# A change to a kernel

A Trainium2 kernel in Tile. Each change is traced through the code before it is run; then its result is given, and at the end why.

## The inputs

From the reference program:

~~~python
D_MODEL = 1024
BATCH = 1
SEQ = 256
DEPTH = 1
ATTN_HEAD_DIM = 128
ATTN_HEADS = D_MODEL // ATTN_HEAD_DIM
D_ATTN = ATTN_HEADS * ATTN_HEAD_DIM
MOBA_BLOCK = 256
MOBA_TOPK = 3
MOBA_QCHUNK = 8
SSM_HEAD_DIM = 64
D_SSM = D_MODEL
SSM_HEADS = D_SSM // SSM_HEAD_DIM
SSM_GROUPS = 2
SSM_STATE = 128
SSM_CONV = 4
SSM_CHUNK = 256
D_XBC = D_SSM + 2 * SSM_GROUPS * SSM_STATE
D_MIX = D_ATTN + D_SSM
D_IN = 3 * D_ATTN + D_SSM + D_XBC + SSM_HEADS
D_FF = ((8 * D_MODEL // 3) + 255) // 256 * 256
FFN_CONV = 3
N_MOD = 6
EPS = 1e-6
DT_MIN = 1e-3
DT_MAX = 1e-1
kernel_name = "hybrid_ssd_moba_convffn_adaln"
_drawn_inputs = setup_inputs
def setup_inputs(seed: int = 0) -> dict:
    key = jax.random.key(seed)
    ks = jax.random.split(key, 24)
    f32 = jnp.float32
    def nrm(k, shape, s):
        return jax.random.normal(k, shape, f32) * s
    def gain(k, shape):
        return 1.0 + 0.02 * jax.random.normal(k, shape, f32)
    dt0 = jnp.exp(jax.random.uniform(ks[10], (DEPTH, SSM_HEADS), f32)
                  * (math.log(DT_MAX) - math.log(DT_MIN)) + math.log(DT_MIN))
    return {
        "x": jax.random.normal(ks[0], (BATCH, SEQ, D_MODEL), f32),
        "c": jax.random.normal(ks[1], (BATCH, D_MODEL), f32),
        "w_ada": nrm(ks[2], (DEPTH, D_MODEL, N_MOD * D_MODEL), 0.5 * D_MODEL ** -0.5),
        "b_ada": nrm(ks[3], (DEPTH, N_MOD * D_MODEL), 0.02),
        "norm1_g": gain(ks[4], (DEPTH, D_MODEL)),
        "w_in": nrm(ks[5], (DEPTH, D_MODEL, D_IN), D_MODEL ** -0.5),
        "q_norm_g": gain(ks[6], (DEPTH, ATTN_HEAD_DIM)),
        "k_norm_g": gain(ks[7], (DEPTH, ATTN_HEAD_DIM)),
        "conv_ssm_w": nrm(ks[8], (DEPTH, SSM_CONV, D_XBC), SSM_CONV ** -0.5),
        "conv_ssm_b": nrm(ks[9], (DEPTH, D_XBC), 0.02),
        "dt_bias": dt0 + jnp.log(-jnp.expm1(-dt0)),
        "a_log": jnp.log(jax.random.uniform(ks[11], (DEPTH, SSM_HEADS), f32, minval=1.0, maxval=16.0)),
        "d_skip": gain(ks[12], (DEPTH, SSM_HEADS)),
        "ssm_norm_g": gain(ks[13], (DEPTH, D_SSM)),
        "attn_norm_g": gain(ks[14], (DEPTH, D_ATTN)),
        "w_out": nrm(ks[15], (DEPTH, D_MIX, D_MODEL), D_MIX ** -0.5),
        "norm2_g": gain(ks[16], (DEPTH, D_MODEL)),
        "w_up": nrm(ks[17], (DEPTH, D_MODEL, 2 * D_FF), D_MODEL ** -0.5),
        "conv_ffn_w": nrm(ks[18], (DEPTH, FFN_CONV, 2 * D_FF), FFN_CONV ** -0.5),
        "conv_ffn_b": nrm(ks[19], (DEPTH, 2 * D_FF), 0.02),
        "w_down": nrm(ks[20], (DEPTH, D_FF, D_MODEL), D_FF ** -0.5),
    }
def setup_inputs(seed=0):
    import zlib
    import numpy as np
    out = dict(_drawn_inputs(seed))
    spreads = {}
    factors = {'norm1_g': 8.0,
     'q_norm_g': 8.0,
     'k_norm_g': 8.0,
     'conv_ssm_b': 22.701,
     'd_skip': 64.0,
     'ssm_norm_g': 24.23,
     'attn_norm_g': 25.277,
     'norm2_g': 8.0,
     'conv_ffn_b': 8.0}
    for name, (base, spread) in spreads.items():
        noise = np.random.default_rng([zlib.crc32(name.encode()), seed]).standard_normal(out[name].shape)
        drawn = base * np.exp(spread * noise) if base else spread * noise
        out[name] = __import__('jax').numpy.asarray(drawn.astype(out[name].dtype))
    for name, factor in factors.items():
        out[name] = (out[name] * factor).astype(out[name].dtype)
    return out
~~~

## The kernel

This version passes the check below.

~~~python
from contextlib import ExitStack
import concourse.bass as bass
import concourse.tile as tile
from concourse import mybir
from concourse.masks import make_identity
from concourse._compat import with_exitstack
F32 = mybir.dt.float32
F32R = mybir.dt.float32r
AF = mybir.ActivationFunctionType
OP = mybir.AluOpType
AX = mybir.AxisListType
S = 256
D = 1024
KT = D // 128
NH = 8
SH = 16
D_FF = 2816
NF = D_FF // 128
EPS = 1e-6
LAG = 2
NEG = -1.0e30
SCALE = 128.0 ** -0.5
N_VEC = 48 + 8 + 12 * 4 + 12 + 8 * 2 + 8 + 8 + 44 * 3 + 44 + 1 + 2
V_BADA = 0
V_N1 = 48
V_N2 = 56
V_CW = 64
V_CB = 112
V_DSK = 124
V_SNG = 132
V_ANG = 140
V_FW = 148
V_FB = 280
V_QG = 324
V_KG = 325
V_DTB = 326
V_ALL = 327
@with_exitstack
def mixer_ffn(ctx: ExitStack, tc: tile.TileContext, xT_d, c_d, vec_d, alog_d, ada_d,
              win1_d, winz_d, winq_d, wout_d, wup_d, wdn_d, out_d):
    nc = tc.nc
    sb = ctx.enter_context(tc.tile_pool(name="sb", bufs=1))
    ps = ctx.enter_context(tc.tile_pool(name="ps", bufs=1, space=bass.MemoryType.PSUM))
    dr = ctx.enter_context(tc.tile_pool(name="dr", bufs=1, space=bass.MemoryType.DRAM))
    act, dve, pool, pe, sp = nc.scalar, nc.vector, nc.gpsimd, nc.tensor, nc.sync
    def T(shape, name, dt=F32, tag=None):
        return sb.tile(shape, dt, name=name, tag=tag or name)
    class Ring:
        def __init__(self, n, shape, name, dt=F32, tiles=None, tag=None):
            self.t = tiles or [T(shape, f"{name}{i}", dt, tag=f"{tag or name}{i}") for i in range(n)]
            self.i = -1
        def __call__(self):
            self.i += 1
            return self.t[self.i % len(self.t)]
    bank = [ps.tile([128, 512], F32, name=f"bank{i}") for i in range(8)]
    RAW, HL, ADA, LA = 5, 6, 3, 3
    raw_r = Ring(RAW, [128, 1024], "raw")
    hi_r = Ring(HL, [128, 1024], "whi", F32R)
    lo_r = Ring(HL, [128, 1024], "wlo", F32R)
    ada_r = Ring(ADA, [128, 1024], "ada")
    chunks = []
    for kt in range(KT):
        chunks.append((win1_d[kt, :, 0:1024], 1024))
        chunks.append((win1_d[kt, :, 1024:1936], 912))
    chunks += [(winz_d[i], 1024) for i in range(5)]
    chunks += [(winq_d[i], 1024) for i in range(24)]
    chunks += [(wout_d[i], 1024) for i in range(16)]
    for i in range(NF + LAG):
        if i < NF:
            chunks.append((wup_d[i], 1024))
            chunks.append((wup_d[NF + i], 1024))
        if i >= LAG:
            chunks.append((wdn_d[i - LAG], 1024))
    NCHUNK = len(chunks)
    items = []
    for kt in range(KT):
        items += [("a", 2 * kt), ("a", 2 * kt + 1), ("w", 2 * kt), ("w", 2 * kt + 1)]
    na = 16
    for i in range(16, NCHUNK):
        items.append(("w", i))
        if 23 <= i and na < 40 or i >= 72 and i % 3 == 0 and na < 48:
            items.append(("a", na))
            na += 1
    st = {"item": 0, "split": 0, "get": 0, "afree": 0}
    raws, adas, ready = {}, {}, {}
    def advance():
        while st["item"] < len(items):
            kind, i = items[st["item"]]
            if kind == "w":
                if i >= st["split"] + RAW:
                    return
                ap, n = chunks[i]
                t = raw_r()
                sp.dma_start(t[:, :n], ap)
                raws[i] = (t, n)
            else:
                if i >= st["afree"] + ADA:
                    return
                t = ada_r()
                sp.dma_start(t, ada_d[i])
                adas[i] = t
            st["item"] += 1
    def split():
        i = st["split"]
        t, w = raws.pop(i)
        hi, lo = hi_r(), lo_r()
        act.activation(hi[:, :w], t[:, :w], AF.Copy)
        dve.tensor_tensor(lo[:, :w], t[:, :w], hi[:, :w].bitcast(F32), op=OP.subtract)
        ready[i] = (hi, lo)
        st["split"] += 1
        advance()
    def prep(la=LA):
        while st["split"] < min(st["get"] + 1 + la, NCHUNK):
            split()
    def get(la=LA):
        prep(la)
        i = st["get"]
        st["get"] += 1
        return ready.pop(i)
    cb = T([128, 1024], "cb")
    vec = T([128, V_ALL], "vec")
    alog = T([128, SH], "alog")
    xT = T([128, KT, S], "xT")
    sp.dma_start(cb, bass.AP(tensor=c_d.tensor, offset=c_d.offset, ap=[[0, 128], [1, D]]))
    act.dma_start(vec, vec_d)
    act.dma_start(alog, bass.AP(tensor=alog_d.tensor, offset=alog_d.offset, ap=[[0, 128], [1, SH]]))
    sp.dma_start(xT[:, 0:4], xT_d[:, 0:4])
    sp.dma_start(xT[:, 4:8], xT_d[:, 4:8])
    advance()
    epsc = T([128, 1], "epsc")
    pool.memset(epsc, EPS)
    ident = T([128, 128], "ident")
    make_identity(nc, ident)
    ones = T([128, 128], "ones")
    pool.memset(ones, 1.0)
    tri = T([128, 384], "tri")
    pool.memset(tri, 1.0)
    for o in (0, 256):
        pool.affine_select(out=tri[:, o:o + 128], in_=tri[:, o:o + 128], compare_op=OP.is_ge, fill=0.0,
                           base=0, pattern=[[1, 128]], channel_multiplier=-1)
    mask = T([128, 128], "mask")
    pool.memset(mask, 0.0)
    pool.affine_select(out=mask, in_=mask, compare_op=OP.is_ge, fill=NEG, base=0,
                       pattern=[[-1, 128]], channel_multiplier=1)
    mod = T([128, 48], "mod")
    junk = T([128, 1024], "junk", mybir.dt.bfloat16)
    sc = cb
    act.activation(sc, cb, AF.Silu)
    warm = T([128, 1], "warm")
    act.activation(warm, epsc, AF.Sqrt)
    def ada_dve(i):
        t = adas.pop(i)
        dve.scalar_tensor_tensor(junk, t, 1.0, sc, op0=OP.mult, op1=OP.mult, accum_out=mod[:, i:i + 1])
        st["afree"] = i + 1
        advance()
    def ada_mul(i):
        pool.tensor_tensor(adas[i], adas[i], sc, op=OP.mult)
    def ada_sum(i):
        t = adas.pop(i)
        act.activation(t, t, AF.Copy, accum_out=mod[:, i:i + 1])
        st["afree"] = i + 1
        advance()
    def ada_bias(a, b):
        dve.tensor_tensor(mod[:, a:b], mod[:, a:b], vec[:, V_BADA + a:V_BADA + b], op=OP.add)
    hbuf = Ring(3, [128, S], "hbuf")
    hhi = T([128, KT, S], "hhi", F32R)
    hlo = T([128, KT, S], "hlo", F32R)
    sq_r = Ring(3, [128, S], "sq")
    rt = Ring(2, [128, 4], "rt")
    rb = T([128, S], "rb")
    acc = T([128, S], "accs")
    def rms_sum(parts, n, pb):
        for t in range(2):
            for i, p in enumerate(parts):
                pe.matmul(pb[:, t:t + 1], p[:, t * 128:(t + 1) * 128], ones[:, 0:1],
                          start=(i == 0), stop=(i == len(parts) - 1))
        r = rt()
        act.activation(r[:, 0:2], pb[:, 0:2], AF.Sqrt, bias=epsc, scale=1.0 / n)
        dve.reciprocal(r[:, 2:4], r[:, 0:2])
        return r
    def rms_rows(r, pb, out_sb):
        for t in range(2):
            pe.transpose(pb[:, 256 + t * 128:384 + t * 128], r[:, 2 + t:3 + t].to_broadcast([128, 128]), ident)
        dve.tensor_copy(out_sb, pb[:, 256:512])
    def square_add(i, src, dst, last):
        s = sq_r()
        act.activation(s, src, AF.Square)
        if i == 0:
            pool.tensor_scalar(dst, s, 1.0, None, op0=OP.mult)
        elif i < last:
            pool.tensor_tensor(dst, dst, s, op=OP.add)
        return s
    sq8 = T([128, KT, S], "sq8", tag="big_x")
    for kt in range(KT):
        if kt % 2:
            act.activation(sq8[:, kt], xT[:, kt], AF.Square)
        else:
            dve.tensor_tensor(sq8[:, kt], xT[:, kt], xT[:, kt], op=OP.mult)
    rms_rows(rms_sum([sq8[:, kt] for kt in range(KT)], D, bank[7]), bank[7], rb)
    def h_tile(kt, g, shift, eng):
        xr = hbuf()
        eng.tensor_tensor(xr, xT[:, kt], rb, op=OP.mult)
        h = hbuf()
        dve.tensor_scalar(h, xr, g, shift, op0=OP.mult, op1=OP.add)
        act.activation(hhi[:, kt], h, AF.Copy)
        dve.tensor_tensor(hlo[:, kt], h, hhi[:, kt].bitcast(F32), op=OP.subtract)
    def mm3(out, w, h, start, stop):
        pe.matmul(out, w[0], h[0], start=start, stop=False, skip_group_check=True)
        pe.matmul(out, w[1], h[0], start=False, stop=False, skip_group_check=True)
        pe.matmul(out, w[0], h[1], start=False, stop=stop, skip_group_check=True)
    def sl(w, c):
        return w[0][:, c], w[1][:, c]
    def blk(k):
        return slice(k * 128, k * 128 + 128)
    gcol = T([128, 16], "gcol")
    def half(b, i):
        return bank[b][:, i * 256:i * 256 + 256]
    def s1_acc(i):
        return half(i // 2, i % 2)
    off = {i: (0, i * 128) for i in range(8)}
    off.update({i: (1, (i - 8) * 128) for i in range(8, 12)})
    off.update({13: (1, 512), 14: (1, 640), 15: (1, 768), 12: (1, 896)})
    first = list(range(12)) + [13, 12, 14, 15]
    final = list(range(8)) + [14, 15, 13, 12, 8, 9, 10, 11]
    for kt in range(KT):
        if kt == 0:
            ada_dve(0)
        else:
            ada_sum(2 * kt)
        ada_dve(2 * kt + 1)
        ada_bias(2 * kt, 2 * kt + 2)
        dve.scalar_tensor_tensor(gcol[:, kt:kt + 1], mod[:, 2 * kt:2 * kt + 1], 1.0,
                                 vec[:, V_N1 + kt:V_N1 + kt + 1], op0=OP.add, op1=OP.mult)
        h_tile(kt, gcol[:, kt:kt + 1], mod[:, 2 * kt + 1:2 * kt + 2], pool if kt else dve)
        if kt < KT - 1:
            ada_mul(2 * kt + 2)
        ws = [get(0), get(0)]
        for i in (first if kt == 0 else final):
            c, o = off[i]
            m = 16 if i == 12 else 128
            mm3(s1_acc(i)[:m], sl(ws[c], slice(o, o + m)), (hhi[:, kt], hlo[:, kt]),
                start=(kt == 0 and i in (0, 2, 4, 6, 8, 10, 13, 14)), stop=(kt == KT - 1))
    zs = T([128, 8, S], "zs", tag="big_z")
    xsT = T([128, 8, S], "xsT", tag="big_x")
    xdt = T([128, 2, 1024], "xdt", tag="big_xdt")
    bcT = T([128, 4, S], "bcT")
    cv_r = Ring(4, [128, S], "cv")
    dts = T([16, S], "dts")
    dtc = T([128, 2, SH], "dtc")
    tmp = [T([128, 2, SH], f"tmp{i}") for i in range(5)]
    da = T([128, 2, SH], "da")
    acum = T([128, 2, SH], "acum")
    nacum = T([128, 2, SH], "nacum")
    acT = T([16, S], "acT")
    acd = dr.tile([16, S], F32, name="acd")
    cbm = T([128, 2, 384], "cbm")
    m_r = Ring(4, [128, 384], "m")
    rssm = T([128, 2, S], "rssm")
    accg = [T([128, S], "accg0"), T([128, S], "accg1")]
    qk_r = Ring(3, [128, 512], "qk")
    qT = T([128, NH, S], "qT", tag="big_qT")
    kT = T([128, NH, S], "kT", tag="big_kT")
    vS = T([128, 2, 1024], "vS", tag="big_v")
    ssq = T([128, 4, 8], "ssq")
    rqk = T([128, 4, 8], "rqk")
    gqk = T([128, 1], "gqk")
    pT_r = Ring(3, [128, 384], "pT")
    sm_r = Ring(3, [128, 8], "sm")
    X = {}
    def silu_z(i, src):
        act.activation(zs[:, i], src, AF.Silu)
    def after_s1():
        silu_z(1, s1_acc(14))
        silu_z(2, s1_acc(15))
        silu_z(0, s1_acc(13))
        act.activation(dts, s1_acc(12)[:16], AF.Identity, bias=vec[:16, V_DTB:V_DTB + 1])
    def conv(i):
        src = s1_acc(i)
        a = cv_r()
        w = V_CW + 4 * i
        act.activation(a, src, AF.Identity, bias=vec[:, V_CB + i:V_CB + i + 1], scale=vec[:, w + 3:w + 4])
        for s in (1, 2, 3):
            dve.scalar_tensor_tensor(a[:, s:], src[:, :S - s], vec[:, w + 3 - s:w + 4 - s], a[:, s:],
                                     op0=OP.mult, op1=OP.add)
        act.activation(xsT[:, i] if i < 8 else bcT[:, i - 8], a, AF.Silu)
    def dt_a():
        pb = bank[4]
        for t in range(2):
            pe.transpose(pb[:, t * 16:t * 16 + 16], dts[:, blk(t)], ident[:16, :16])
        x, u, y, z, w = tmp
        dve.tensor_copy(x, pb[:, 0:32].rearrange("p (t h) -> p t h", t=2))
        dve.tensor_scalar(u, x, -1.0, None, op0=OP.mult)
        dve.tensor_tensor(u, u, x, op=OP.min)
        act.activation(y, u, AF.Exp)
        act.activation(alog, alog, AF.Exp)
    def dt_b():
        x, u, y, z, w = tmp
        dve.tensor_scalar(z, y, 2.0, None, op0=OP.add)
        dve.reciprocal(z, z)
        dve.tensor_tensor(z, z, y, op=OP.mult)
        dve.tensor_tensor(w, z, z, op=OP.mult)
        dve.tensor_scalar(y, w, 1.0 / 15, 1.0 / 13, op0=OP.mult, op1=OP.add)
        for n in (11, 9, 7, 5, 3, 1):
            dve.tensor_tensor(y, y, w, op=OP.mult)
            dve.tensor_scalar(y, y, 1.0 / n, None, op0=OP.add)
        dve.tensor_tensor(y, y, z, op=OP.mult)
        dve.tensor_scalar(x, x, 0.0, None, op0=OP.max)
        dve.scalar_tensor_tensor(dtc, y, 2.0, x, op0=OP.mult, op1=OP.add)
        dve.scalar_tensor_tensor(da, dtc, -1.0, alog[:, None, :].to_broadcast([128, 2, SH]),
                                 op0=OP.mult, op1=OP.mult)
    def dt_c():
        pb = bank[4]
        pe.matmul(pb[:, 64:80], tri[:, 0:128], da[:, 0], start=True, stop=True)
        pe.matmul(pb[:, 80:96], tri[:, 128:256], da[:, 0], start=True, stop=False)
        pe.matmul(pb[:, 80:96], tri[:, 256:384], da[:, 1], start=False, stop=True)
        dve.tensor_copy(acum, pb[:, 64:96].rearrange("p (t h) -> p t h", t=2))
        dve.tensor_scalar(nacum, acum, -1.0, None, op0=OP.mult)
    def dt_d():
        pb = bank[4]
        for t in range(2):
            pe.transpose(pb[:16, 128 + t * 128:256 + t * 128], acum[:, t], ident)
        act.activation(acT, pb[:16, 128:384], AF.Copy)
        act.dma_start(acd, acT)
    def c_dot_b(g):
        pb = bank[0]
        pe.matmul(pb[:, 0:256], bcT[:, g, 0:128], bcT[:, 2 + g], start=True, stop=True)
        pe.matmul(pb[:, 256:384], bcT[:, g, 128:256], bcT[:, 2 + g, 128:256], start=True, stop=True)
        dve.tensor_tensor(cbm[:, g], pb[:, 0:384], tri, op=OP.mult)
    def x_by_token(t, hf):
        pb = bank[t]
        for i in range(4):
            pe.transpose(pb[:, blk(i)], xsT[:, hf * 4 + i, blk(t)], ident)
        dve.tensor_tensor(xdt[:, t, hf * 512:(hf + 1) * 512].rearrange("p (h c) -> p h c", c=64),
                          pb.rearrange("p (h c) -> p h c", c=64),
                          dtc[:, t, hf * 8:hf * 8 + 8].unsqueeze(2).to_broadcast([128, 8, 64]), op=OP.mult)
    def ab_load(h):
        if h == 0:
            X["ab"] = Ring(4, [128, S], "ab", tag="cv")
        if h < SH:
            X["ab", h] = X["ab"]()
            sp.dma_start(X["ab", h], acd[h:h + 1, :].to_broadcast([128, S]))
    def decay(h):
        ab = X.pop(("ab", h))
        m = m_r()
        dve.tensor_scalar(m[:, 0:256], ab, nacum[:, 0, h:h + 1], 0.0, op0=OP.add, op1=OP.min)
        dve.tensor_scalar(m[:, 256:384], ab[:, 128:256], nacum[:, 1, h:h + 1], 0.0, op0=OP.add, op1=OP.min)
        act.activation(m, m, AF.Exp)
        pool.tensor_tensor(m, m, cbm[:, h // 8], op=OP.mult)
        ab_load(h + 4)
        X["m", h] = m
    def ssd_y(i):
        pb = bank[2 + i % 2]
        for j in range(2):
            h = 2 * i + j
            m = X.pop(("m", h))
            o = pb[64 * j:64 * j + 64]
            hs = slice(h * 64, h * 64 + 64)
            pe.matmul(o[:, 0:256], xdt[:, 0, hs], m[:, 0:256], start=True, stop=False, skip_group_check=True)
            pe.matmul(o[:, 128:256], xdt[:, 1, hs], m[:, 256:384], start=False, stop=True, skip_group_check=True)
        dve.scalar_tensor_tensor(xsT[:, i], xsT[:, i], vec[:, V_DSK + i:V_DSK + i + 1], pb[:, 0:256],
                                 op0=OP.mult, op1=OP.add)
        dve.tensor_tensor(xsT[:, i], xsT[:, i], zs[:, i], op=OP.mult)
        square_add(i % 4, xsT[:, i], accg[i // 4], 4)
    def ssm_sum(g):
        X["rs", g] = rms_sum([accg[g]], 512, bank[g])
    def ssm_rows(g):
        rms_rows(X.pop(("rs", g)), bank[g], rssm[:, g])
    def ssm_alloc():
        X["yhi"] = T([128, 8, S], "yhi", F32R, tag="big_z")
        X["ylo"] = T([128, 8, S], "ylo", F32R, tag="big_xdt")
    def scaled(src, g, r, hi, lo):
        y = hbuf()
        dve.scalar_tensor_tensor(y, src, g, r, op0=OP.mult, op1=OP.mult)
        act.activation(hi, y, AF.Copy)
        dve.tensor_tensor(lo, y, hi.bitcast(F32), op=OP.subtract)
    def ssm_out(i):
        scaled(xsT[:, i], vec[:, V_SNG + i:V_SNG + i + 1], rssm[:, i // 4], X["yhi"][:, i], X["ylo"][:, i])
    def v_evac(hf, bs):
        for t in range(2):
            act.activation(vS[:, t, hf * 512:(hf + 1) * 512], bs[t], AF.Copy)
    def qk_evac(m, hf, t, b):
        c = 2 * m + t
        x = qk_r()
        act.activation(x, b, AF.Copy)
        for i in range(4):
            j = sq_r()
            act.activation(j[:, 0:128], x[:, blk(i)], AF.Square, accum_out=ssq[:, c, hf * 4 + i:hf * 4 + i + 1])
        X["qk", m, hf, t] = x
    def qk_scale(m, hf, t):
        c = 2 * m + t
        hs = slice(hf * 4, hf * 4 + 4)
        rr = rqk[:, c, hs]
        act.activation(rr, ssq[:, c, hs], AF.Sqrt, bias=epsc, scale=1.0 / 128)
        dve.reciprocal(rr, rr)
        if m == 0:
            dve.tensor_scalar(rr, rr, SCALE, None, op0=OP.mult)
        else:
            x = X["qk", m, hf, t]
            x3 = x.rearrange("p (h d) -> p h d", d=128)
            dve.tensor_tensor(x3, x3, rr.unsqueeze(2).to_broadcast([128, 4, 128]), op=OP.mult)
    def qk_trans(m, hf, t):
        x = X.pop(("qk", m, hf, t))
        pb = bank[t]
        for i in range(4):
            pe.transpose(pb[:, blk(i)], x[:, blk(i)], ident)
        dst = (qT, kT)[m][:, hf * 4:hf * 4 + 4, blk(t)]
        src = pb.rearrange("p (h c) -> p h c", c=128)
        if m == 0:
            act.activation(dst, src, AF.Copy)
        else:
            act.activation(dst, src, AF.Copy, scale=gqk)
    def attn_alloc():
        X["p"] = Ring(4, [128, 384], "p", tag="m")
        X["yat"] = T([128, 8, S], "yat", tag="big_x")
    def scores(h):
        pb = bank[h % 2]
        pe.matmul(pb[:, 0:128], qT[:, h, 0:128], kT[:, h, 0:128], start=True, stop=True)
        pe.matmul(pb[:, 128:384], qT[:, h, 128:256], kT[:, h], start=True, stop=True)
        p = X["p"]()
        s = sm_r()
        r0, r1 = rqk[:, 0, h:h + 1], rqk[:, 1, h:h + 1]
        dve.scalar_tensor_tensor(p[:, 0:128], pb[:, 0:128], r0, mask, op0=OP.mult, op1=OP.add)
        dve.tensor_scalar(p[:, 128:256], pb[:, 128:256], r1, None, op0=OP.mult)
        dve.scalar_tensor_tensor(p[:, 256:384], pb[:, 256:384], r1, mask, op0=OP.mult, op1=OP.add)
        dve.tensor_reduce(s[:, 0:1], p[:, 0:128], axis=AX.X, op=OP.max, negate=True)
        act.activation(p[:, 0:128], p[:, 0:128], AF.Exp, bias=s[:, 0:1], accum_out=s[:, 2:3])
        dve.tensor_reduce(s[:, 1:2], p[:, 128:384], axis=AX.X, op=OP.max, negate=True)
        act.activation(p[:, 128:384], p[:, 128:384], AF.Exp, bias=s[:, 1:2], accum_out=s[:, 3:4])
        X["p", h] = p, s
    def softmax(h):
        p, s = X["p", h]
        dve.reciprocal(s[:, 4:6], s[:, 2:4])
        dve.tensor_scalar(p[:, 0:128], p[:, 0:128], s[:, 4:5], None, op0=OP.mult)
        dve.tensor_scalar(p[:, 128:384], p[:, 128:384], s[:, 5:6], None, op0=OP.mult)
    def ptrans(h):
        p, _ = X.pop(("p", h))
        pb = bank[2]
        for i in range(3):
            pe.transpose(pb[:, blk(i)], p[:, blk(i)], ident)
        pt = pT_r()
        act.activation(pt, pb[:, 0:384], AF.Copy)
        X["pt", h] = pt
    def pv(h):
        pt = X.pop(("pt", h))
        pb = bank[3]
        pe.matmul(pb[:, 0:256], vS[:, 0, blk(h)], pt[:, 0:256], start=True, stop=False, skip_group_check=True)
        pe.matmul(pb[:, 128:256], vS[:, 1, blk(h)], pt[:, 256:384], start=False, stop=True, skip_group_check=True)
        yat = X["yat"]
        act.activation(yat[:, h], pb[:, 0:256], AF.Copy)
        square_add(h, yat[:, h], acc, 8)
    def attn_sum():
        X["ra"] = rms_sum([acc], D, bank[0])
    def attn_rows():
        rms_rows(X.pop("ra"), bank[0], rb)
        X["ahi"] = T([128, 8, S], "ahi", F32R, tag="big_qT")
        X["alo"] = T([128, 8, S], "alo", F32R, tag="big_kT")
    def attn_out(i):
        scaled(X["yat"][:, i], vec[:, V_ANG + i:V_ANG + i + 1], rb, X["ahi"][:, i], X["alo"][:, i])
    at = {}
    def put(u, f, *a):
        at.setdefault(u, []).append((f, a))
    put(0, after_s1)
    put(0, conv, 8)
    put(0, conv, 9)
    put(1, conv, 10)
    put(1, conv, 11)
    put(1, dt_a)
    put(2, dt_b)
    put(3, dt_c)
    put(4, dt_d)
    for i in range(8):
        put(2 + i, conv, i)
    put(4, c_dot_b, 0)
    put(5, c_dot_b, 1)
    put(6, x_by_token, 0, 0)
    put(7, x_by_token, 1, 0)
    put(10, x_by_token, 0, 1)
    put(11, x_by_token, 1, 1)
    Y0 = 12
    for h in range(4):
        put(10, ab_load, h)
    for i in range(8):
        put(Y0 - 1 + i, decay, 2 * i)
        put(Y0 - 1 + i, decay, 2 * i + 1)
        put(Y0 + i, ssd_y, i)
    put(Y0 + 5, ssm_sum, 0)
    put(Y0 + 6, ssm_rows, 0)
    put(Y0 + 9, ssm_sum, 1)
    put(Y0 + 10, ssm_rows, 1)
    put(Y0 + 9, ssm_alloc)
    for i in range(8):
        put(Y0 + 10 + i // 2 if i >= 4 else Y0 + 9 + i // 2, ssm_out, i)
    for j in range(4):
        m, hf = divmod(j, 2)
        u = 5 + 4 * (j + 1)
        for t in range(2):
            put(u, qk_scale, m, hf, t)
            put(u + 1, qk_trans, m, hf, t)
    put(4, lambda: dve.tensor_tensor(gqk, vec[:, V_QG:V_QG + 1], vec[:, V_KG:V_KG + 1], op=OP.mult))
    A0 = 23
    put(A0, attn_alloc)
    for h in range(8):
        put(A0 + h, scores, h)
        put(A0 + h + 1, softmax, h)
        put(A0 + h + 2, ptrans, h)
        put(A0 + h + 4, pv, h)
    put(A0 + 12, attn_sum)
    put(A0 + 13, attn_rows)
    for i in range(8):
        put(A0 + 13, attn_out, i)
    for i in range(16, 40):
        u = i - 14
        put(u, ada_mul, i)
        put(u + 1, ada_sum, i)
    put(28, ada_bias, 16, 40)
    def side(u):
        for f, a in at.pop(u, []):
            f(*a)
    zo = [half(b, 0) for b in (7, 6, 5, 7, 6)]
    for i in range(5):
        w = get()
        side(i)
        for kt in range(KT):
            mm3(zo[i], sl(w, blk(kt)), (hhi[:, kt], hlo[:, kt]), start=(kt == 0), stop=(kt == KT - 1))
        silu_z(3 + i, zo[i])
    for j in range(6):
        m, hf = divmod(j, 2)
        bs = (bank[4], bank[6]) if j % 2 else (bank[5], bank[7])
        for q4 in range(4):
            w = get()
            side(5 + 4 * j + q4)
            for k2 in range(2):
                kt = q4 * 2 + k2
                wc = slice(k2 * 512, k2 * 512 + 512)
                for t in range(2):
                    pe.matmul(bs[t], hhi[:, kt, blk(t)], w[0][:, wc], start=(kt == 0), stop=False)
                    pe.matmul(bs[t], hhi[:, kt, blk(t)], w[1][:, wc], start=False, stop=False)
                    pe.matmul(bs[t], hlo[:, kt, blk(t)], w[0][:, wc], start=False, stop=(kt == KT - 1))
        if m == 2:
            v_evac(hf, bs)
        else:
            for t in range(2):
                qk_evac(m, hf, t, bs[t])
    def oacc(d):
        return half((5, 7, 4, 6)[d // 2], d % 2)
    for d in range(8):
        w = get()
        side(29 + d)
        for kt in range(8):
            mm3(oacc(d), sl(w, blk(kt)), (X["yhi"][:, kt], X["ylo"][:, kt]), start=(kt == 0 and d % 2 == 0), stop=False)
    assert not at, at
    for d in range(8):
        w = get()
        for kt in range(8):
            mm3(oacc(d), sl(w, blk(kt)), (X["ahi"][:, kt], X["alo"][:, kt]), start=False, stop=(kt == 7))
        if d % 2:
            for e in (d - 1, d):
                dve.scalar_tensor_tensor(xT[:, e], oacc(e), mod[:, 16 + e:17 + e], xT[:, e], op0=OP.mult, op1=OP.add)
                s = square_add(e, xT[:, e], acc, 7)
    dve.scalar_tensor_tensor(gcol[:, 8:16], mod[:, 24:40:2], 1.0, vec[:, V_N2:V_N2 + 8], op0=OP.add, op1=OP.mult)
    prep()
    rms_rows(rms_sum([acc, s], D, bank[0]), bank[0], rb)
    for kt in range(KT):
        h_tile(kt, gcol[:, 8 + kt:9 + kt], mod[:, 25 + 2 * kt:26 + 2 * kt], pool if kt % 2 else dve)
    fbuf = T([128, 8, S], "fbuf", tag="big_v")
    fsp = T([128, 8, S], "fsp", F32R, tag="big_z")
    obuf = T([128, 8, S], "obuf", tag="big_x")
    cg_r = Ring(4, None, None, tiles=[fbuf[:, j] for j in range(4)])
    cv2_r = Ring(4, None, None, tiles=[fbuf[:, 4 + j] for j in range(4)])
    fhi_r = Ring(4, None, None, tiles=[fsp[:, j] for j in range(4)])
    flo_r = Ring(4, None, None, tiles=[fsp[:, 4 + j] for j in range(4)])
    def fconv(a, i, src):
        w = V_FW + 3 * i
        act.activation(a, src, AF.Identity, bias=vec[:, V_FB + i:V_FB + i + 1], scale=vec[:, w + 2:w + 3])
        for s in (1, 2):
            dve.scalar_tensor_tensor(a[:, s:], src[:, :S - s], vec[:, w + 2 - s:w + 3 - s], a[:, s:],
                                     op0=OP.mult, op1=OP.add)
    def down(f, first, last):
        w = get()
        for d in range(8):
            mm3(oacc(d), sl(w, blk(d)), f, start=(first and d % 2 == 0), stop=last)
    def up(i):
        w = get()
        pg, pv_ = half(2 * i % 4, 0), half((2 * i + 1) % 4, 0)
        for kt in range(KT):
            mm3(pg, sl(w, blk(kt)), (hhi[:, kt], hlo[:, kt]), start=(kt == 0), stop=(kt == KT - 1))
        g, v = cg_r(), cv2_r()
        fconv(g, i, pg)
        act.activation(g, g, AF.Silu)
        w = get()
        for kt in range(KT):
            mm3(pv_, sl(w, blk(kt)), (hhi[:, kt], hlo[:, kt]), start=(kt == 0), stop=(kt == KT - 1))
        fconv(v, NF + i, pv_)
        dve.tensor_tensor(v, v, g, op=OP.mult)
        fh, fl = fhi_r(), flo_r()
        act.activation(fh, v, AF.Copy)
        dve.tensor_tensor(fl, v, fh.bitcast(F32), op=OP.subtract)
        return fh, fl
    fs = {}
    for i in range(NF + LAG):
        if i < NF:
            fs[i] = up(i)
        if i >= LAG:
            down(fs.pop(i - LAG), i == LAG, i == NF + LAG - 1)
        if 4 <= i < 12:
            ada_mul(36 + i)
        if 5 <= i < 13:
            ada_sum(35 + i)
        if i == 13:
            ada_bias(40, 48)
    for d in range(0, 8, 2):
        for e in (d, d + 1):
            dve.scalar_tensor_tensor(obuf[:, e], oacc(e), mod[:, 40 + e:41 + e], xT[:, e], op0=OP.mult, op1=OP.add)
        sp.dma_start(out_d[:, d:d + 2], obuf[:, d:d + 2])
def kernel(**inputs):
    import numpy as np
    import concourse.bacc as _bacc
    import concourse.tile as _tile
    from concourse import mybir as _mybir
    from concourse.bass_utils import run_bass_kernel_spmd as _run
    a = {k: np.asarray(v) for k, v in inputs.items()}
    def cols(v):
        return v.reshape(-1, 128).T
    x = a["x"][0]
    w_in = a["w_in"][0]
    arr = {}
    arr["xT"] = x.T.reshape(KT, 128, S).transpose(1, 0, 2)
    arr["c"] = a["c"][0]
    sec = lambda s: [s * 8 + i for i in range(8)]
    pair = lambda u, v: [t for i in range(8) for t in (u * 8 + i, v * 8 + i)]
    mod_order = pair(1, 0) + sec(2) + pair(4, 3) + sec(5)
    wada = a["w_ada"][0].T.reshape(48, 128, D)[mod_order]
    arr["ada"] = wada
    bada = a["b_ada"][0].reshape(48, 128)[mod_order].T
    dtb = np.zeros((128, 1), np.float32)
    dtb[:SH, 0] = a["dt_bias"][0]
    dsk = np.repeat(a["d_skip"][0], 64)
    vec = [bada, cols(a["norm1_g"][0]), cols(a["norm2_g"][0]),
           a["conv_ssm_w"][0].reshape(4, 12, 128).transpose(2, 1, 0).reshape(128, 48),
           cols(a["conv_ssm_b"][0]), cols(dsk), cols(a["ssm_norm_g"][0]), cols(a["attn_norm_g"][0]),
           a["conv_ffn_w"][0].reshape(3, 44, 128).transpose(2, 1, 0).reshape(128, 132),
           cols(a["conv_ffn_b"][0]), a["q_norm_g"][0][:, None], a["k_norm_g"][0][:, None], dtb]
    arr["vec"] = np.concatenate(vec, axis=1)
    arr["alog"] = a["a_log"][0]
    q, k, v, z, xbc, dt = np.split(w_in, [1024, 2048, 3072, 4096, 5632], axis=1)
    arr["win1"] = np.concatenate([xbc, z[:, :384], dt], axis=1).reshape(KT, 128, 1936)
    def tiles(w):
        n = w.shape[1] // 128
        kt = w.shape[0] // 128
        return w.reshape(kt, 128, n, 128).transpose(2, 1, 0, 3).reshape(n, 128, kt * 128)
    arr["winz"] = tiles(z[:, 384:])
    arr["winq"] = np.concatenate([q, k, v], axis=1).reshape(4, 2, 128, 6, 512).transpose(3, 0, 2, 1, 4).reshape(24, 128, 1024)
    w_out = a["w_out"][0]
    arr["wout"] = np.concatenate([tiles(w_out[1024:]), tiles(w_out[:1024])], axis=0)
    arr["wup"] = tiles(a["w_up"][0])
    arr["wdn"] = a["w_down"][0].reshape(NF, 128, D)
    nc = _bacc.Bacc("TRN2", target_bir_lowering=False, num_devices=1)
    arrays, args = {}, []
    for name in ["xT", "c", "vec", "alog", "ada", "win1", "winz", "winq", "wout", "wup", "wdn"]:
        t = np.ascontiguousarray(arr[name])
        arrays[f"in_{name}_dram"] = t
        args.append(nc.dram_tensor(f"in_{name}_dram", t.shape, _mybir.dt.from_np(t.dtype), kind="ExternalInput").ap())
    args.append(nc.dram_tensor("out_0_dram", (128, KT, S), _mybir.dt.from_np(np.dtype("float32")),
                               kind="ExternalOutput").ap())
    with _tile.TileContext(nc) as tc:
        mixer_ffn(tc, *args)
    r = _run(nc, [arrays], core_ids=[0])
    o = np.asarray(r.results[0]["out_0_dram"])
    return o.transpose(2, 1, 0).reshape(1, S, D)
~~~

## The check

Each version is built for the chip and then run in the instruction-level simulator with its race detector on. The run must end, and the outputs must be finite and agree with the reference within bounds. A version can fail by a data race, a semaphore race, a deadlock, NaN or inf, wrong values, a read of memory that it has not written, or a refusal by the build. The simulator fills memory that was never written with NaN and refuses most reads of bytes that still belong to an earlier tile. Tile gives a tile its slot at its first write; tiles of one tag take their slots in the order in which the code first writes them, while other ready work may be reordered; a deadlock over slots is found when the kernel is built.

## Change 1, to the kernel above

~~~diff
--- before.py
+++ after.py
@@ -6,6 +6,7 @@
 from concourse._compat import with_exitstack
 F32 = mybir.dt.float32
 F32R = mybir.dt.float32r
+I32 = mybir.dt.int32
 AF = mybir.ActivationFunctionType
 OP = mybir.AluOpType
 AX = mybir.AxisListType
@@ -58,6 +59,8 @@
     hi_r = Ring(HL, [128, 1024], "whi", F32R)
     lo_r = Ring(HL, [128, 1024], "wlo", F32R)
     ada_r = Ring(ADA, [128, 1024], "ada")
+    ada_x = [T([128, 2, 1024], f"adax{j}", tag=t) for j, t in enumerate(("big_qT", "big_kT", "big_v"))]
+    ada_s1 = Ring(0, None, None, tiles=ada_r.t + [t[:, j] for t in ada_x for j in range(2)])
     chunks = []
     for kt in range(KT):
         chunks.append((win1_d[kt, :, 0:1024], 1024))
@@ -94,9 +97,9 @@
                 sp.dma_start(t[:, :n], ap)
                 raws[i] = (t, n)
             else:
-                if i >= st["afree"] + ADA:
+                if i >= st["afree"] + (9 if i < 16 else ADA):
                     return
-                t = ada_r()
+                t = ada_s1() if i < 16 else ada_r()
                 sp.dma_start(t, ada_d[i])
                 adas[i] = t
             st["item"] += 1
@@ -118,10 +121,11 @@
         st["get"] += 1
         return ready.pop(i)
     cb = T([128, 1024], "cb")
+    crow = T([1, D], "crow", tag="big_xdt")
     vec = T([128, V_ALL], "vec")
     alog = T([128, SH], "alog")
     xT = T([128, KT, S], "xT")
-    sp.dma_start(cb, bass.AP(tensor=c_d.tensor, offset=c_d.offset, ap=[[0, 128], [1, D]]))
+    sp.dma_start(crow, c_d)
     act.dma_start(vec, vec_d)
     act.dma_start(alog, bass.AP(tensor=alog_d.tensor, offset=alog_d.offset, ap=[[0, 128], [1, SH]]))
     sp.dma_start(xT[:, 0:4], xT_d[:, 0:4])
@@ -143,9 +147,15 @@
     pool.affine_select(out=mask, in_=mask, compare_op=OP.is_ge, fill=NEG, base=0,
                        pattern=[[-1, 128]], channel_multiplier=1)
     mod = T([128, 48], "mod")
+    for j in range(8):
+        pe.matmul(bank[2][:, 0:128], ident, ones, start=True, stop=True)
+    act.activation(alog, alog, AF.Exp)
+    sc = cb
+    for j in range(2):
+        b = bank[j]
+        pe.matmul(b, ones[0:1, :], crow[:, j * 512:(j + 1) * 512], start=True, stop=True)
+        act.activation(sc[:, j * 512:(j + 1) * 512], b, AF.Silu)
     junk = T([128, 1024], "junk", mybir.dt.bfloat16)
-    sc = cb
-    act.activation(sc, cb, AF.Silu)
     warm = T([128, 1], "warm")
     act.activation(warm, epsc, AF.Sqrt)
     def ada_dve(i):
@@ -175,12 +185,23 @@
                 pe.matmul(pb[:, t:t + 1], p[:, t * 128:(t + 1) * 128], ones[:, 0:1],
                           start=(i == 0), stop=(i == len(parts) - 1))
         r = rt()
-        act.activation(r[:, 0:2], pb[:, 0:2], AF.Sqrt, bias=epsc, scale=1.0 / n)
-        dve.reciprocal(r[:, 2:4], r[:, 0:2])
+        act.activation(r[:, 2:4], pb[:, 0:2], AF.Sqrt, bias=epsc, scale=1.0 / n)
+        dve.reciprocal(r[:, 0:2], r[:, 2:4])
         return r
+    nw = [T([128, 32], "nw0"), T([128, 32], "nw1")]
+    nwi = T([128, 32], "nwi", I32)
+    def rsqrt(out, x, n, w):
+        m, t, i = nw[0][:, :w], nw[1][:, :w], nwi[:, :w]
+        dve.tensor_scalar(m, x, 1.0 / n, EPS, op0=OP.mult, op1=OP.add)
+        dve.tensor_scalar(i, m.bitcast(I32), 1, None, op0=OP.arith_shift_right)
+        dve.tensor_scalar(out.bitcast(I32), i, -1.0, 1597463007.0, op0=OP.mult, op1=OP.add)
+        for _ in range(3):
+            dve.tensor_tensor(t, out, out, op=OP.mult)
+            dve.scalar_tensor_tensor(t, t, -0.5, m, op0=OP.mult, op1=OP.mult)
+            dve.scalar_tensor_tensor(out, t, 1.5, out, op0=OP.add, op1=OP.mult)
     def rms_rows(r, pb, out_sb):
         for t in range(2):
-            pe.transpose(pb[:, 256 + t * 128:384 + t * 128], r[:, 2 + t:3 + t].to_broadcast([128, 128]), ident)
+            pe.transpose(pb[:, 256 + t * 128:384 + t * 128], r[:, t:t + 1].to_broadcast([128, 128]), ident)
         dve.tensor_copy(out_sb, pb[:, 256:512])
     def square_add(i, src, dst, last):
         s = sq_r()
@@ -221,7 +242,7 @@
     off.update({i: (1, (i - 8) * 128) for i in range(8, 12)})
     off.update({13: (1, 512), 14: (1, 640), 15: (1, 768), 12: (1, 896)})
     first = list(range(12)) + [13, 12, 14, 15]
-    final = list(range(8)) + [14, 15, 13, 12, 8, 9, 10, 11]
+    final = list(range(8)) + [12, 14, 15, 13, 8, 9, 10, 11]
     for kt in range(KT):
         if kt == 0:
             ada_dve(0)
@@ -261,8 +282,8 @@
     qT = T([128, NH, S], "qT", tag="big_qT")
     kT = T([128, NH, S], "kT", tag="big_kT")
     vS = T([128, 2, 1024], "vS", tag="big_v")
-    ssq = T([128, 4, 8], "ssq")
-    rqk = T([128, 4, 8], "rqk")
+    ssq = T([128, 2, 2, 2, 4], "ssq")
+    rqk = T([128, 2, 2, 2, 4], "rqk")
     gqk = T([128, 1], "gqk")
     pT_r = Ring(3, [128, 384], "pT")
     sm_r = Ring(3, [128, 8], "sm")
@@ -270,10 +291,10 @@
     def silu_z(i, src):
         act.activation(zs[:, i], src, AF.Silu)
     def after_s1():
+        act.activation(dts, s1_acc(12)[:16], AF.Identity, bias=vec[:16, V_DTB:V_DTB + 1])
         silu_z(1, s1_acc(14))
         silu_z(2, s1_acc(15))
         silu_z(0, s1_acc(13))
-        act.activation(dts, s1_acc(12)[:16], AF.Identity, bias=vec[:16, V_DTB:V_DTB + 1])
     def conv(i):
         src = s1_acc(i)
         a = cv_r()
@@ -292,7 +313,6 @@
         dve.tensor_scalar(u, x, -1.0, None, op0=OP.mult)
         dve.tensor_tensor(u, u, x, op=OP.min)
         act.activation(y, u, AF.Exp)
-        act.activation(alog, alog, AF.Exp)
     def dt_b():
         x, u, y, z, w = tmp
         dve.tensor_scalar(z, y, 2.0, None, op0=OP.add)
@@ -361,10 +381,17 @@
                                  op0=OP.mult, op1=OP.add)
         dve.tensor_tensor(xsT[:, i], xsT[:, i], zs[:, i], op=OP.mult)
         square_add(i % 4, xsT[:, i], accg[i // 4], 4)
-    def ssm_sum(g):
-        X["rs", g] = rms_sum([accg[g]], 512, bank[g])
-    def ssm_rows(g):
-        rms_rows(X.pop(("rs", g)), bank[g], rssm[:, g])
+    def tok_sum(o, x):
+        for t in range(2):
+            pe.matmul(o[:, t:t + 1], x[:, blk(t)], ones[:, 0:1], start=True, stop=True)
+    def ssm_sum():
+        for g in range(2):
+            tok_sum(bank[0][:, 2 * g:2 * g + 2], accg[g])
+        X["rs"] = rt()
+        rsqrt(X["rs"], bank[0][:, 0:4], 512, 4)
+    def ssm_rows():
+        for g in range(2):
+            rms_rows(X["rs"][:, 2 * g:2 * g + 2], bank[g], rssm[:, g])
     def ssm_alloc():
         X["yhi"] = T([128, 8, S], "yhi", F32R, tag="big_z")
         X["ylo"] = T([128, 8, S], "ylo", F32R, tag="big_xdt")
@@ -379,25 +406,20 @@
         for t in range(2):
             act.activation(vS[:, t, hf * 512:(hf + 1) * 512], bs[t], AF.Copy)
     def qk_evac(m, hf, t, b):
-        c = 2 * m + t
         x = qk_r()
         act.activation(x, b, AF.Copy)
         for i in range(4):
             j = sq_r()
-            act.activation(j[:, 0:128], x[:, blk(i)], AF.Square, accum_out=ssq[:, c, hf * 4 + i:hf * 4 + i + 1])
+            dve.scalar_tensor_tensor(j[:, 0:128], x[:, blk(i)], 1.0, x[:, blk(i)], op0=OP.mult, op1=OP.mult,
+                                     accum_out=ssq[:, m, hf, t, i:i + 1])
         X["qk", m, hf, t] = x
-    def qk_scale(m, hf, t):
-        c = 2 * m + t
-        hs = slice(hf * 4, hf * 4 + 4)
-        rr = rqk[:, c, hs]
-        act.activation(rr, ssq[:, c, hs], AF.Sqrt, bias=epsc, scale=1.0 / 128)
-        dve.reciprocal(rr, rr)
-        if m == 0:
-            dve.tensor_scalar(rr, rr, SCALE, None, op0=OP.mult)
-        else:
-            x = X["qk", m, hf, t]
-            x3 = x.rearrange("p (h d) -> p h d", d=128)
-            dve.tensor_tensor(x3, x3, rr.unsqueeze(2).to_broadcast([128, 4, 128]), op=OP.mult)
+    def qk_rsqrt(a, b):
+        f = ssq.rearrange("p m h t i -> p (m h t i)")
+        r = rqk.rearrange("p m h t i -> p (m h t i)")
+        rsqrt(r[:, a:b], f[:, a:b], 128, b - a)
+    def k_scale(hf, t):
+        x3 = X["qk", 1, hf, t].rearrange("p (h d) -> p h d", d=128)
+        dve.tensor_tensor(x3, x3, rqk[:, 1, hf, t].unsqueeze(2).to_broadcast([128, 4, 128]), op=OP.mult)
     def qk_trans(m, hf, t):
         x = X.pop(("qk", m, hf, t))
         pb = bank[t]
@@ -418,7 +440,7 @@
         pe.matmul(pb[:, 128:384], qT[:, h, 128:256], kT[:, h], start=True, stop=True)
         p = X["p"]()
         s = sm_r()
-        r0, r1 = rqk[:, 0, h:h + 1], rqk[:, 1, h:h + 1]
+        r0, r1 = (rqk[:, 0, h // 4, t, h % 4:h % 4 + 1] for t in range(2))
         dve.scalar_tensor_tensor(p[:, 0:128], pb[:, 0:128], r0, mask, op0=OP.mult, op1=OP.add)
         dve.tensor_scalar(p[:, 128:256], pb[:, 128:256], r1, None, op0=OP.mult)
         dve.scalar_tensor_tensor(p[:, 256:384], pb[:, 256:384], r1, mask, op0=OP.mult, op1=OP.add)
@@ -449,7 +471,9 @@
         act.activation(yat[:, h], pb[:, 0:256], AF.Copy)
         square_add(h, yat[:, h], acc, 8)
     def attn_sum():
-        X["ra"] = rms_sum([acc], D, bank[0])
+        tok_sum(bank[0], acc)
+        X["ra"] = rt()
+        rsqrt(X["ra"][:, 0:2], bank[0][:, 0:2], D, 2)
     def attn_rows():
         rms_rows(X.pop("ra"), bank[0], rb)
         X["ahi"] = T([128, 8, S], "ahi", F32R, tag="big_qT")
@@ -483,21 +507,23 @@
         put(Y0 - 1 + i, decay, 2 * i)
         put(Y0 - 1 + i, decay, 2 * i + 1)
         put(Y0 + i, ssd_y, i)
-    put(Y0 + 5, ssm_sum, 0)
-    put(Y0 + 6, ssm_rows, 0)
-    put(Y0 + 9, ssm_sum, 1)
-    put(Y0 + 10, ssm_rows, 1)
-    put(Y0 + 9, ssm_alloc)
+    put(Y0 + 9, ssm_sum)
+    put(Y0 + 10, ssm_rows)
+    put(Y0 + 10, ssm_alloc)
     for i in range(8):
-        put(Y0 + 10 + i // 2 if i >= 4 else Y0 + 9 + i // 2, ssm_out, i)
-    for j in range(4):
-        m, hf = divmod(j, 2)
-        u = 5 + 4 * (j + 1)
-        for t in range(2):
-            put(u, qk_scale, m, hf, t)
-            put(u + 1, qk_trans, m, hf, t)
-    put(4, lambda: dve.tensor_tensor(gqk, vec[:, V_QG:V_QG + 1], vec[:, V_KG:V_KG + 1], op=OP.mult))
-    A0 = 23
+        put(Y0 + 10 + i // 2, ssm_out, i)
+    for t in range(2):
+        put(10, qk_trans, 0, 0, t)
+        put(14, qk_trans, 0, 1, t)
+        put(17, k_scale, 0, t)
+        put(18, qk_trans, 1, 0, t)
+        put(21, k_scale, 1, t)
+        put(22, qk_trans, 1, 1, t)
+    at[17].insert(len(at[17]) - 2, (qk_rsqrt, (0, 24)))
+    at[21].insert(len(at[21]) - 2, (qk_rsqrt, (24, 32)))
+    put(4, lambda: dve.scalar_tensor_tensor(gqk, vec[:, V_QG:V_QG + 1], SCALE, vec[:, V_KG:V_KG + 1],
+                                            op0=OP.mult, op1=OP.mult))
+    A0 = 20
     put(A0, attn_alloc)
     for h in range(8):
         put(A0 + h, scores, h)
@@ -549,6 +575,7 @@
         for kt in range(8):
             mm3(oacc(d), sl(w, blk(kt)), (X["yhi"][:, kt], X["ylo"][:, kt]), start=(kt == 0 and d % 2 == 0), stop=False)
     assert not at, at
+    tail = []
     for d in range(8):
         w = get()
         for kt in range(8):
@@ -556,10 +583,11 @@
         if d % 2:
             for e in (d - 1, d):
                 dve.scalar_tensor_tensor(xT[:, e], oacc(e), mod[:, 16 + e:17 + e], xT[:, e], op0=OP.mult, op1=OP.add)
-                s = square_add(e, xT[:, e], acc, 7)
+                s = square_add(e, xT[:, e], acc, 6)
+                tail.append(s)
     dve.scalar_tensor_tensor(gcol[:, 8:16], mod[:, 24:40:2], 1.0, vec[:, V_N2:V_N2 + 8], op0=OP.add, op1=OP.mult)
     prep()
-    rms_rows(rms_sum([acc, s], D, bank[0]), bank[0], rb)
+    rms_rows(rms_sum([acc] + tail[6:], D, bank[0]), bank[0], rb)
     for kt in range(KT):
         h_tile(kt, gcol[:, 8 + kt:9 + kt], mod[:, 25 + 2 * kt:26 + 2 * kt], pool if kt % 2 else dve)
     fbuf = T([128, 8, S], "fbuf", tag="big_v")
@@ -625,7 +653,7 @@
     w_in = a["w_in"][0]
     arr = {}
     arr["xT"] = x.T.reshape(KT, 128, S).transpose(1, 0, 2)
-    arr["c"] = a["c"][0]
+    arr["c"] = a["c"]
     sec = lambda s: [s * 8 + i for i in range(8)]
     pair = lambda u, v: [t for i in range(8) for t in (u * 8 + i, v * 8 + i)]
     mod_order = pair(1, 0) + sec(2) + pair(4, 3) + sec(5)
~~~

### Trace

1. Hunks in order.
- `I32` alias.
- `ada_x`: three [128,2,1024] tiles on tags big_qT, big_kT, big_v; ring `ada_s1` of 9 slots.
- `advance`: ada chunks 0..15 use `ada_s1`, 9 ahead.
- `crow` [1,1024] on tag big_xdt; c loaded as one row.
- Eight warm matmuls into bank 2; `alog` Exp moved up; c broadcast by K=1 matmuls into banks 0, 1; Silu into `cb`.
- `rms_sum` swaps columns; DVE `rsqrt` with `nw`, `nwi`; `rms_rows` reads `r[:, t]`.
- `final` reordered.
- `ssq`, `rqk` become [128,2,2,2,4].
- `after_s1` reordered; Exp removed from `dt_a`.
- `tok_sum`, joint `ssm_sum`, `ssm_rows`.
- `qk_evac` squares on DVE; `qk_rsqrt`, `k_scale`; `scores` indices; `attn_sum`.
- Schedule: ssm slots, qk slots, SCALE into `gqk`, `A0 = 20`.
- `tail` of squares; host `c` shape (1,1024).

2. Ada ring. Chunks 0..8 take ada0..2 and six halves of `ada_x`; chunks 9..15 take slots 0..6, each issued only when `afree` ≥ i−8, after the reader of chunk i−9 is traced. Chunks 9, 10, 11 sit in ada0..2. Chunk 16 takes `ada_r()` slot 0 when `16 < afree + 3`, so afree ≥ 14 and chunk 9 is consumed. All `ada_x` accesses end in stage 1, before `qT`, `kT`, `vS` are written. Each is 8192 bytes per partition, equal to the tag's size. No overwrite here.

3. Broadcast of c. `crow` is written by its DMA; `ones[0:1, :]` is [1,128], the moving operand [1,512], the output one bank. `sc` is now written only by the two Silu calls, both traced before `ada_dve(0)`. Stage 1 restarts banks 0, 1, 2 with `start` at i = 0, 2, 4. `crow` is finished before `xdt` is first written at slot 6. `alog` gets Exp exactly once, after its DMA. Sound.

4. `final` order. For kt ≥ 1 no matmul has `start`, so order within the group does not matter; `first` is untouched.

5. `rsqrt`. `m` is fp32 from one PSUM or SBUF input. The seed is 1597463007 − (bits >> 1) computed in fp32, off by at most about 128 in the low bits, roughly 1e-5 relative; three Newton steps from a 3.5% seed reach fp32 accuracy. `t = -0.5*y²*m`, `out = (t+1.5)*out` is the right iteration. Whether the builder accepts `arith_shift_right` with immediate 1 on int32, the Trainium skill does not say.

6. `ssm_sum`: four single matmuls with start and stop into columns 0..3 of bank 0. The Trainium skill, PSUM — Partial Sum Buffer, states that a first matmul clears bits and not data, so earlier columns survive. `X["rs"][:, 2g:2g+2]` matches `r[:, t]` in `rms_rows`. `attn_sum` fills columns 0:2 likewise.

7. Scaling. SCALE moves from the q factor into `gqk`, applied once to k. `rqk[:, 0, h//4, t, h%4]` matches `ssq[:, m, hf, t, i]`. Group j evacuates after slot 8+4j: q halves after 8 and 12, k halves after 16 and 20. Range 0:24 at slot 17 covers q and k half 0; 24:32 at slot 21 covers k half 1. The inserts land before the two `k_scale` entries. These close.

8. Does `scores` find `kT` written? `kT[:, 0:4]` is written at slot 18, `kT[:, 4:8]` at slot 22. `scores(h)` runs at 20+h: h=0 at 20, h=3 at 23, h=4 at 24. Written in time.

9. Does `pv` find `vS` written? `pv(h)` is at A0+h+4 = 24+h. `v_evac(0)` follows the q4 loop of j=4, whose slots are 21, 22, 23, 24; `side(24)` is called inside q4=3, before that chunk's matmuls and before `v_evac(hf, bs)`. So `pv(0)` is traced first and its `pe.matmul(pb[:, 0:256], vS[:, 0, blk(h)], ...)` reads `vS` with no prior write under that name. With A0 = 23, `pv(0)` was at 27. For the second half: `v_evac(1)` follows slot 28, and `pv(4)` at slot 28 reads `vS[:, 0, 512:640]` before it; previously it sat at 31. The bytes of tag big_v last belonged to `adax2`. Two reads of unwritten `vS`, in program order, on every schedule.

10. Tag big_x. `yat` is first written in `pv(0)` at slot 24, by `act.activation(yat[:, h], pb[:, 0:256], AF.Copy)`. The pool has bufs=1, so the slot waits for release of `xsT`, after all its readers. `ssm_out(i)` is now at 22 + i//2: i=4,5 at 24, i=6,7 at 25. In slot 24 the `ssm_out` entries precede `pv`; at slot 25 `ssm_out(6)`, `ssm_out(7)` read `xsT` after the `yat` write in code order. Is there a cycle? `yat` write waits on the DVE reads in `scaled` for i=6, 7. Those write `hbuf` slots, last read by `ssm_out(3..5)`; i=6 needs slot of i=3, i=7 that of i=4, none depending on `pv`. Tags big_x and hbuf differ, so ready work may move ahead. Inputs `rssm` come from slot 22. No cycle follows from these lines.

11. Other tags. Ring `p` on tags m0..m3: `scores(0)` at 20 follows `ssd_y(7)` at 19. `yhi` on big_z is first written at 22, after the last `zs` read at 19. `ahi` on big_qT at 33, after `scores(7)` at 27, and `yhi` use unaffected. `at` keys end at 33, inside `side(29 + d)`.

12. Could the early `vS` read deadlock at build? A read is not a first write; it has no producer edge. `v_evac(0)` gets a write-after-read edge on `pv(0)`, whose other inputs (`pt` from `ptrans(0)` at 22) do not need `vS`. How the builder treats a read of a tile not yet given its slot is not in the printed lines. Even if tolerated for head 0, `pv(4)` reads columns 512:640 that `vS` has not written, still holding `adax2` data.

13. Tail. `square_add(e, ..., 6)` accumulates e=0..5; e=6, 7 are `tail[6:]`, distinct slots of the 3-deep `sq_r`, with no `sq_r()` call before `rms_sum`. All eight squares are summed.

14. Space. New: `nw` and `nwi` at 128 bytes each, offset by nothing larger; `crow` and `ada_x` share tags. Growth is small.

15. Weighing. The certain fault is `pv(0)` and `pv(4)` reading `vS` before `v_evac` writes it, bytes that still belong to `adax2`; the simulator refuses such reads. A slot deadlock on big_x showed no cycle, and a refusal of the integer shift or of the unallocated read is only possible. The forecast is a read of memory not written by this tile.

Verdict before the run: it reads memory that it has not written, or goes out of bounds (chance of passing: 3 in 100).

### Result

The version read memory that it had not written, or went out of bounds.

~~~text
RuntimeError: Attempt to read data for sbuf tensor vS_742 (id: 91) accessed memory that's potentially conflicting with
  - adax2_93 (line 48, id: 28)
~~~

## Trying a fix

Step 9 found it: `A0 = 20` puts `pv(0)` in slot 24 and `pv(4)` in slot 28, each before its half's `v_evac`. The message's `vS_742` is that unwritten tile, `adax2_93` the earlier `big_v` owner. Delaying `pv` one slot supplies both halves and keeps `A0`.

~~~diff
--- before.py
+++ after.py
@@ -530,5 +530,5 @@
         put(A0 + h + 1, softmax, h)
         put(A0 + h + 2, ptrans, h)
-        put(A0 + h + 4, pv, h)
+        put(A0 + h + 5, pv, h)
     put(A0 + 12, attn_sum)
     put(A0 + 13, attn_rows)
~~~

`pv(0)` lands in slot 25 and `pv(4)` in 29, after their evacuations; `pv(7)` in 32 still precedes `attn_sum`. Each `pv(h)` is listed before `ptrans(h + 3)`, so three `pT_r` buffers suffice. `yat` is now first written after `ssm_out(7)` reads `xsT`. No space is added. The remaining risk is a hidden numerical or race fault elsewhere in the change, such as the integer seed of `rsqrt`; a pass is likely. Chance of passing: 89 in 100.

The patched version passed the check.

The pass confirms that the one-line delay cures the fault and that no second fault remained for this check to report; the patched version was not run on a chip. `A0 = 20` and the rest of the change stay. Given up is one slot of the advance that the change made for `pv`: each call is now two slots earlier than in the kernel, not three. No run tested the other hunks alone.

## Why change 1 failed

The check refuses most reads of bytes that still belong to an earlier tile, the matmul reads of `vS` in `pv` included, so in the traced order each `pv` has to follow the `v_evac` that fills its half of `vS`. Before the change `A0 = 23` protected these lines, with `pv(0)` at slot 27 and `pv(4)` at 31. By the code's order a chip would be harmed too: heads 0 and 4 would multiply leftover ada data in place of v (not run).

The trace in hindsight. Step 9 decided it, and it holds.

Steps 5, 10 and 12 left open how the build would respond. The run reached the simulator, so the build accepted `arith_shift_right` and the early read, and found no slot deadlock on big_x. The premature `pv(4)` is the same slip in the second half and is not shown by the message; in the patched version `pv(4)` is at 29. There `pv(0)` at 25 also follows `ssm_out(6)` and `ssm_out(7)` in code order, which removes the ordering examined in step 10.

To carry over. When a base constant of a slot schedule such as `A0` is moved earlier, recompute the slot of every consumer and compare it with each producer, including producers like `v_evac` that are traced after the inner loop and outside the schedule table.
